# A change to a kernel

A Trainium2 kernel in Tile. Each change is traced through the code before it is run; then its result is given, and at the end why.

## The inputs

From the reference program:

~~~python
D_MODEL = 1024
BATCH = 1
SEQ = 256
DEPTH = 2
MEM_LEN = 256
SSM_WIDTH = D_MODEL // 2
SSM_GROUP = 16
SSM_GROUPS = SSM_WIDTH // SSM_GROUP
SSM_STATE = 64
DIFF_WIDTH = D_MODEL - SSM_WIDTH
DIFF_HEADS = 4
DIFF_V_DIM = DIFF_WIDTH // DIFF_HEADS
DIFF_QK_DIM = DIFF_V_DIM // 2
MIX_WIDTH = SSM_WIDTH + DIFF_WIDTH
IN_PROJ_WIDTH = SSM_WIDTH + 3 * DIFF_WIDTH
XATTN_HEADS = 4
XATTN_HEAD_DIM = D_MODEL // XATTN_HEADS
D_FF = ((8 * D_MODEL // 3 + 127) // 128) * 128
NUM_BUCKETS = 32
MAX_DISTANCE = 128
Q_BLOCK = 128
EPS = 1e-6
kernel_name = "hybrid_s5_diffattn_macaron_decoder"
~~~

The reference program's inputs, by name, type and shape:

~~~text
x: float32 [1, 256, 1024]
mem: float32 [1, 256, 1024]
rel_bias: float32 [32, 4]
ffn1_norm: float32 [2, 1024]
ffn1_w_gate: float32 [2, 1024, 2816]
ffn1_w_up: float32 [2, 1024, 2816]
ffn1_w_down: float32 [2, 2816, 1024]
mix_norm: float32 [2, 1024]
w_in: float32 [2, 1024, 2048]
ssm_lambda_re: float32 [2, 32, 64]
ssm_lambda_im: float32 [2, 32, 64]
ssm_b_re: float32 [2, 32, 64, 16]
ssm_b_im: float32 [2, 32, 64, 16]
ssm_c_re: float32 [2, 32, 16, 64]
ssm_c_im: float32 [2, 32, 16, 64]
ssm_d: float32 [2, 32, 16]
ssm_log_dt: float32 [2, 32]
ssm_w_glu: float32 [2, 512, 1024]
ssm_b_glu: float32 [2, 1024]
ssm_out_norm: float32 [2, 512]
diff_lambda_q1: float32 [2, 64]
diff_lambda_k1: float32 [2, 64]
diff_lambda_q2: float32 [2, 64]
diff_lambda_k2: float32 [2, 64]
diff_subln: float32 [2, 128]
w_out: float32 [2, 1024, 1024]
xattn_norm: float32 [2, 1024]
mem_norm: float32 [2, 1024]
xattn_wq: float32 [2, 1024, 1024]
xattn_wkv: float32 [2, 1024, 2048]
xattn_wo: float32 [2, 1024, 1024]
ffn2_norm: float32 [2, 1024]
ffn2_w_gate: float32 [2, 1024, 2816]
ffn2_w_up: float32 [2, 1024, 2816]
ffn2_w_down: float32 [2, 2816, 1024]
final_norm: float32 [1024]
~~~

## The kernel

This version passes the check below. Parts that the changes do not touch are left out, as marked.

~~~python
import heapq
import math
from contextlib import ExitStack, contextmanager
import numpy as np
import concourse.bass as bass
import concourse.tile as tile
from concourse import mybir
from concourse.masks import make_identity
F32 = mybir.dt.float32
F32R = mybir.dt.float32r
BF16 = mybir.dt.bfloat16
I32 = mybir.dt.int32
AF = mybir.ActivationFunctionType
ALU = mybir.AluOpType
AX = mybir.AxisListType
L = 2
D = 1024
T = 256
DFF = 2816
NCH = DFF // 256
EPS = 1e-6
NGAIN = 45
GOFF = {"ffn1": 0, "mix": 8, "xattn": 16, "mem": 24, "ffn2": 32, "ssm": 40, "sub": 44}
MAGIC = 12582912.0
NUM_BUCKETS = 32
MAX_DISTANCE = 128
NEG = -1.0e30
LAG = 2
N_RAW = 4
N_W = 5
N_S4 = 12
N_T5 = 3
LEAD = 4.0
STEP = 1.28
MARGIN = 0.2
BURST = 0.8
GAP = 0.01
WARM = (8, 6)
ACCW = 0.8
TPW = 0.3
MMW = 0.8
START = (22.0, 34.0)
def rel_bucket(n):
    n = np.maximum(n, 0)
    half = NUM_BUCKETS // 2
    nf = np.maximum(n, 1).astype(np.float32)
    large = half + (
        np.log(nf / np.float32(half)) / np.float32(math.log(MAX_DISTANCE / half)) * np.float32(NUM_BUCKETS - half)
    ).astype(np.int32)
    return np.where(n < half, n, np.minimum(large, NUM_BUCKETS - 1))
def host_constants():
    oh = np.zeros((33, 384), np.float32)
    for x in range(383):
        rel = 255 - x
        oh[int(rel_bucket(np.array(rel))) if rel >= 0 else 32, x] = 1.0
    cst = np.zeros((128, 144), np.float32)
    cst[:, 0:64] = np.arange(64, dtype=np.float32)
    cst[:, 65:128] = 1.0
    for e in range(2):
        cst[64 * e:64 * e + 16, 128:144] = np.eye(16, dtype=np.float32)
    return oh, cst
def stream_plan():
    plan = []
    for l in range(L):
        def ffn(nm):
            for j in range(NCH):
                for kp in range(4):
                    plan.append((nm + "_gu", l, 4 * j + kp, "A", (nm, l, 2 * kp), 4 if j == 0 and len(plan) >= 4 else 1))
                if j >= LAG:
                    for f in range(2):
                        plan.append((nm + "_dn", l, 2 * (j - LAG) + f, "B", None, 1))
            for n in range(2 * (NCH - LAG), 2 * NCH):
                plan.append((nm + "_dn", l, n, "B", None, 2 * LAG))
        def chunk(nm, c, norm, skew):
            for kp in range(4):
                plan.append((nm, l, 4 * c + kp, "A", (norm, l, 2 * kp), skew))
        ffn("ffn1")
        for c in range(4):
            chunk("w_in", c, "mix", 4 if c == 0 else 1)
        for c in range(3):
            chunk("wkv", c, "mem", 1)
        for k in range(4):
            plan.append(("w_glu", l, k, "B", None, 4))
        for k in (4, 5, 6, 7, 0, 1, 2, 3):
            plan.append(("w_out", l, k, "B", ("ssm", l, k) if k < 4 else ("sub", l, 0), 4))
        for c in range(2):
            chunk("wq", c, "xattn", 4 if c == 0 else 1)
        chunk("wkv", 3, "mem", 1)
        for k in range(8):
            plan.append(("wo", l, k, "B", None, 4))
        ffn("ffn2")
    need, at, i = [], 0.0, 0
    while i < len(plan):
        n = plan[i][5]
        need += [at + STEP * k for k in range(n)]
        at += 2 * STEP * n
        i += n
    return plan, need
class Task:
    def __init__(self, gen, now):
        self.gen, self.t, self.done, self.waiters = gen, now, False, []
        self.pe = -1.0
class Clock:
    def __init__(self, nc):
        self.nc = nc
        self.now = 0.0
        self.busy = {"act": 0.0, "dve": 0.0, "pool": 0.0}
        self.heap = []
        self.seq = 0
        self.main = Task(None, 0.0)
        self.cur = self.main
        self.table = None
    def spawn(self, gen, at=None):
        t = Task(gen, self.now if at is None else at)
        self.push(t, t.t)
        return t
    def push(self, task, wake):
        self.seq += 1
        heapq.heappush(self.heap, (wake, self.seq, task))
    def resume(self, task):
        prev, self.cur = self.cur, task
# ... lines 122 to 139 left out
        self.cur = prev
    @contextmanager
    def aside(self):
        t = self.cur.t
        yield
        self.cur.t = t
    def run_due(self):
        now = self.now
        while self.heap and self.heap[0][0] <= now and self.now - now < BURST:
            self.resume(heapq.heappop(self.heap)[2])
    def wait(self, *tasks):
        for task in tasks:
            while not task.done:
                wake, _, x = heapq.heappop(self.heap)
                self.now = max(self.now, wake)
                self.resume(x)
    def step_idle(self):
        wake, _, x = heapq.heappop(self.heap)
        self.now = max(self.now, wake)
        self.resume(x)
    def drain(self):
        while self.heap:
            wake, _, x = heapq.heappop(self.heap)
            self.now = max(self.now, wake)
            self.resume(x)
    def engine(self, e, cost):
        t = self.cur
        start = max(self.busy[e], t.t + 0.13)
        self.busy[e] = start + cost
        t.t = start + cost
    def pe(self, cost):
        t = self.cur
        if t is not self.main and t.t > t.pe:
            self.now = max(self.now, t.t + 0.13)
        self.now += cost
        t.t = t.pe = max(t.t, self.now)
def width(ap):
    n = 1
    for s in ap.shape[1:]:
        n *= s
    return n
class Vector:
    def __init__(self, clock):
        self.c, self.e = clock, clock.nc.vector
    def _run(self, name, n, rate, *a, **k):
        r = getattr(self.e, name)(*a, **k)
        self.c.engine("dve", n * rate + 0.07)
        return r
    def tensor_tensor(self, out, *a, **k):
        return self._run("tensor_tensor", width(out), 1.04e-3, out, *a, **k)
    def scalar_tensor_tensor(self, out, *a, **k):
        return self._run("scalar_tensor_tensor", width(out), 1.04e-3, out, *a, **k)
    def tensor_tensor_scan(self, out, *a, **k):
        return self._run("tensor_tensor_scan", width(out), 1.04e-3, out, *a, **k)
    def tensor_scalar(self, out, *a, **k):
        return self._run("tensor_scalar", width(out), 0.52e-3, out, *a, **k)
    def tensor_copy(self, out, *a, **k):
        return self._run("tensor_copy", width(out), 0.52e-3, out, *a, **k)
    def memset(self, out, *a, **k):
        return self._run("memset", width(out), 0.3e-3, out, *a, **k)
    def reciprocal(self, out, *a, **k):
        return self._run("reciprocal", width(out), 1.04e-3, out, *a, **k)
    def tensor_reduce(self, out, in_, **k):
        return self._run("tensor_reduce", width(in_), 1.04e-3, out, in_, **k)
class Scalar:
    def __init__(self, clock):
        self.c, self.e = clock, clock.nc.scalar
    def activation(self, out, in_, func, **k):
        r = self.e.activation(out, in_, func, **k)
        cost = width(in_) * 0.833e-3 + 0.095 + (0.093 if k.get("accum_out") is not None else 0.0)
        if func not in (AF.Copy, AF.Square) and func != self.c.table:
            self.c.table = func
            cost += 1.28
        self.c.engine("act", cost)
        return r
    def dma_start(self, *a, **k):
        r = self.e.dma_start(*a, **k)
        self.c.engine("act", 0.05)
        self.c.cur.t += 2.2
        return r
class Pool:
    def __init__(self, clock):
        self.c, self.e = clock, clock.nc.gpsimd
    def __getattr__(self, name):
        f = getattr(self.e, name)
        def g(out, *a, **k):
            r = f(out, *a, **k)
            if name == "dma_start":
                self.c.engine("pool", 1.0)
                self.c.cur.t += 2.5
            else:
                self.c.engine("pool", width(out) * 2.2e-3 + 0.2)
            return r
        return g
class Tensor:
    def __init__(self, clock):
        self.c, self.e = clock, clock.nc.tensor
    def matmul(self, out, lhsT, rhs, **k):
        r = self.e.matmul(out, lhsT, rhs, **k)
        n = width(out)
        cost = n / 2400.0 + 0.0025
        if lhsT.dtype == F32:
            cost *= 4
            if lhsT.shape[0] <= 64:
                cost /= 2
        self.c.pe(max(cost, 0.027))
        return r
    def transpose(self, out, in_, ident):
        r = self.e.transpose(out, in_, ident)
        self.c.pe(0.109)
        return r
class Trunk:
    def __init__(self, ctx, tc, io):
        self.tc, self.io = tc, io
        self.c = Clock(tc.nc)
        self.v, self.a, self.g, self.p = Vector(self.c), Scalar(self.c), Pool(self.c), Tensor(self.c)
        P = lambda name, bufs, **kw: ctx.enter_context(tc.tile_pool(name=name, bufs=bufs, **kw))
        self.const = P("const", 1)
        self.xp = P("xp", 2)
        self.rawp = P("raw", N_RAW)
        self.hip = P("hi", N_W)
        self.lop = P("lo", N_W)
        self.tab = P("tab", 1)
        self.s4 = P("s4", N_S4)
        self.zp = P("zp", 4)
        self.gp = P("gp", 2)
        self.tp5 = P("tp5", N_T5)
        self.jp = P("jp", 1)
        self.sm = P("sm", 4)
        self.sp1 = P("sp1", 1)
        self.acc = P("acc", 4, space=bass.MemoryType.PSUM)
        self.mm = P("mm", 2, space=bass.MemoryType.PSUM)
        self.tp = P("tp", 2, space=bass.MemoryType.PSUM)
        self.dram = P("dram", 1, space=bass.MemoryType.DRAM)
        self.plan, self.need = stream_plan()
        self.main = 0.0
        self.upos = self.nload = self.nsplit = self.nfree = 0
        self.raw, self.w = {}, {}
        self.stream = Task(None, 0.0)
        self.nacc = self.nmm = 0
        self.accfree = [0.0, 0.0]
        self.mmfree = [0.0, 0.0]
        self.tpfree, self.tpown = [0.0, 0.0], {}
    def s4t(self, shape, dt=F32, name="s4"):
        return self.s4.tile(shape, dt, tag="s4", name=name)
    def t5t(self, name):
        return self.tp5.tile([128, 512], F32, tag="t5", name=name)
    def small(self, n, name):
        return self.sm.tile([128, n], F32, tag=f"{name}{n}", name=name)
    def tpt(self):
        p = self.tp.tile([128, 512], F32, tag="tp", name="tp")
        self.tpown[id(p)] = (p, len(self.tpfree))
        self.tpfree.append(math.inf)
        return p
    def tp_done(self, p):
        self.tpfree[self.tpown.pop(id(p))[1]] = self.c.cur.t
    def tp_wait(self):
        while self.tpfree[-2] + TPW > self.c.now:
            yield max(self.c.now + 0.01, min(self.tpfree[-2] + TPW, self.c.now + 0.3))
    def mmt(self):
        c = self.c
        while self.nmm >= 2 or (c.heap and c.heap[0][0] + MMW <= self.mmfree[0] > c.now + MMW):
            c.step_idle()
        self.mmfree.pop(0)
        self.nmm += 1
        return self.mm.tile([128, 512], F32, tag="mm", name="mm")
    def acct(self):
        assert self.nacc < 2
        self.nacc += 1
        self.accfree.pop(0)
        return [self.acc.tile([128, 512], F32, tag="acc", name="acc") for _ in range(2)]
    def acc_done(self):
        self.nacc -= 1
        self.accfree.append(self.c.cur.t)
    def mm_done(self):
        self.nmm -= 1
        self.mmfree.append(self.c.cur.t)
    def acc_wait(self):
        while self.nacc >= 2 or self.accfree[0] + ACCW > self.c.now:
            yield self.c.now + 0.25 if self.nacc >= 2 else self.accfree[0] + ACCW
    def acc_main(self):
        while self.nacc >= 2:
            self.c.step_idle()
        return self.acct()
    def xt(self):
        return [self.xp.tile([128, 8, 128], F32R, tag=k, name=k) for k in ("xh", "xl")]
    def copy(self, out, in_, scale=1.0):
        self.a.activation(out, in_, AF.Copy, scale=scale)
    def split(self, hi, lo, src):
        self.a.activation(hi, src, AF.Copy)
        self.v.tensor_tensor(lo, src, hi.bitcast(F32), op=ALU.subtract)
    def rstd(self, r, ssq, n, wd):
        self.g.tensor_scalar(r, ssq, 1.0 / wd, EPS, op0=ALU.mult, op1=ALU.add)
        self.g.tensor_tensor(r, r, self.mhalf[:, 0:n], op=ALU.pow)
    def square_sum(self, src, acc):
        j = self.jp.tile([128, 1024], BF16, tag="junk", name="junk")
        self.a.activation(j[:, 0:width(src)], src, AF.Square, accum_out=acc)
    def transpose4(self, src, cols):
        p = self.tpt()
        for i, c in enumerate(cols):
            self.p.transpose(p[:, 128 * i:128 * i + 128], src[:, c:c + 128], self.ident)
        return p
    def fork(self, *gens):
        return [self.c.spawn(g, self.c.cur.t) for g in gens]
    def feed(self, least=-1):
        c = self.c
        prev, c.cur = c.cur, self.stream
        n = len(self.plan)
        while self.nsplit < 2 * n:
            u, q = divmod(self.nsplit, 2)
            if u >= self.nfree + N_W or (u > least and self.need[u] + q * STEP / 2 > self.main + LEAD):
                break
            self.split_next()
        c.cur = prev
    def split_next(self):
        u, q = divmod(self.nsplit, 2)
        self.load_to(u + 1)
        self.split_unit(u, q)
        self.nsplit += 1
        self.load_to(u + N_RAW + q)
    def load_to(self, m):
        while self.nload < min(m, len(self.plan)):
            r = self.rawp.tile([128, 1024], F32, tag="raw", name="raw")
            self.tc.nc.sync.dma_start(r, self.io["wst"][self.nload])
            self.raw[self.nload] = r
            self.nload += 1
    def split_unit(self, i, q):
        kind, gain = self.plan[i][3:5]
        if q == 0:
            hi = self.hip.tile([128, 1024], F32R, tag="hi", name="whi")
            lo = self.lop.tile([128, 1024], F32R, tag="lo", name="wlo")
# ... lines 371 to 386 left out
    def unit(self, expect):
        i = self.upos
        assert self.plan[i][0] == expect, (i, self.plan[i], expect)
        self.upos += 1
        self.feed(i)
        while self.nsplit < 2 * i + 2:
            self.c.step_idle()
            self.feed(i)
        return self.w.pop(i)
    def free_unit(self):
        self.nfree += 1
    def tick(self, ready):
        self.feed()
        self.c.run_due()
        self.c.now = max(self.c.now, ready + 0.13)
        self.main += STEP / 2
    def mm_a(self, ps, x, w, kt0, first, last):
        for i in range(2):
            self.tick(w[2 + i])
            self.mm_half(ps, x, w, kt0, i, first, last)
    def mm_half(self, ps, x, w, kt0, i, first, last):
        xh, xl = x
        wh, wl = w[:2]
        s = slice(512 * i, 512 * i + 512)
        k = kt0 + i
        self.p.matmul(ps, xh[:, k, :], wh[:, s], start=first and i == 0, stop=False)
        self.p.matmul(ps, xh[:, k, :], wl[:, s], start=False, stop=False)
        self.p.matmul(ps, xl[:, k, :], wh[:, s], start=False, stop=last and i == 1)
    def mm_b(self, acc, xh, xl, w, first, last, halves=(0, 1)):
        wh, wl = w[:2]
        for n in halves:
            self.tick(w[2 + n])
            s = slice(512 * n, 512 * n + 512)
            for p, (a, b) in enumerate(((xh, wh), (xh, wl), (xl, wh))):
                self.p.matmul(acc[n], a, b[:, s], start=first and p == 0, stop=last and p == 2)
    def project(self, name, x, evac, preps=None):
        self.c.run_due()
        ps = [self.mmt(), self.mmt()]
# ... lines 425 to 449 left out
        ps = [self.mmt(), self.mmt()]
        self.x = [self.xt(), self.xt()]
        def tr(t, n):
            p = self.transpose4(self.h[t], [512 * n + 128 * i for i in range(4)])
            o = [a[:, 4 * n:4 * n + 4, :].rearrange("p a b -> p (a b)") for a in self.x[t]]
            self.split(o[0], o[1], p)
            self.tp_done(p)
        def mm(t, k):
            u, q = divmod(k, 2)
            self.main += STEP / 2
            self.mm_half(ps[t], self.x[t], self.w[u], 2 * u, q, k == 0, False)
        def stat(t):
            c.cur = Task(None, c.now)
            self.row_stat(t)
            c.cur = c.main
# ... lines 465 to 468 left out
        def warm(n):
            for _ in range(n):
                self.p.matmul(pz[:, 0:256], z[:, 0:128], z, start=True, stop=True)
# ... lines 472 to 521 left out
    def prep(self, t, acc, coef):
# ... lines 523 to 530 left out
        for n in range(2):
            self.c.cur.t = t0[n]
            yield
            yield from self.tp_wait()
            p = self.transpose4(h, [512 * n + 128 * i for i in range(4)])
            o = [a[:, 4 * n:4 * n + 4, :].rearrange("p a b -> p (a b)") for a in x]
# ... lines 537 to 541 left out
    def row_stat(self, t):
        ssq = self.small(1, "ssq")
        self.r[t] = self.small(1, "rstd")
        self.square_sum(self.h[t], ssq)
        self.rstd(self.r[t], ssq, 1, D)
        self.rt[t] = self.c.cur.t
# ... lines 548 to 553 left out
        def mean(n):
            self.v.tensor_scalar(ms[:, n:n + 1], ssq[:, n:n + 1], 1.0 / D, ms[:, n - 1:n] if n else EPS, op0=ALU.mult, op1=ALU.add)
        def gain(s):
            self.v.tensor_tensor(q[:, s], h[:, s], self.fn[:, s], op=ALU.mult)
        def residual(n):
            s = parts[n]
            a = acc[s.start // 512][:, s.start % 512:s.start % 512 + s.stop - s.start]
            self.v.scalar_tensor_tensor(h[:, s], a, coef, h[:, s], op0=ALU.mult, op1=ALU.add)
            self.square_sum(h[:, s], ssq[:, n:n + 1])
        def gain(s):
            self.v.tensor_tensor(q[:, s], h[:, s], self.fn[:, s], op=ALU.mult)
        def mean(n):
            self.v.tensor_scalar(ms[:, n:n + 1], ssq[:, n:n + 1], 1.0 / D, ms[:, n - 1:n] if n else EPS, op0=ALU.mult, op1=ALU.add)
# ... lines 567 to 585 left out
    def ffn(self, nm, preps, tail):
        bank = {}
        gT = {}
        accs = None
        def evac(j):
            def f(t, ps):
                c = self.c
                if j:
                    yield tasks[j - 1][t]
                c.cur.t = max(c.cur.t, self.rt[t])
                sg = self.gp.tile([128, 256], F32, tag="sg", name="sg")
                g = self.gp.tile([128, 256], F32, tag="g", name="g")
                self.a.activation(sg, ps[:, 0:256], AF.Silu, scale=self.r[t])
                self.v.scalar_tensor_tensor(g, ps[:, 256:512], self.r[t], sg, op0=ALU.mult, op1=ALU.mult)
                self.mm_done()
                yield
                if j not in bank:
                    yield from self.tp_wait()
                    bank[j] = self.tpt()
                    n = 0
                else:
                    n = 1
                p = bank[j]
                for f in range(2):
                    o = f * 256 + t * 128
                    self.p.transpose(p[:, o:o + 128], g[:, f * 128:f * 128 + 128], self.ident)
                if n == 1:
                    hl = self.s4t([128, 2, 512], F32R, name="gT")
                    self.split(hl[:, 0, :], hl[:, 1, :], p)
                    self.tp_done(p)
                    gT[j] = hl
            return f
        def xs(j, f, t):
            o = f * 256 + t * 128
            return gT[j][:, 0, o:o + 128], gT[j][:, 1, o:o + 128]
# ... lines 621 to 640 left out
    def exp_acc(self, out, x, n):
        v = self.v
        k, r, q = (self.sp1.tile([128, n], F32, tag=f"e{i}{n}", name="ex") for i in "krq")
        e = self.sp1.tile([128, n], I32, tag=f"ei{n}", name="ei")
# ... lines 645 to 659 left out
    def round_(self, out, x):
        self.v.tensor_scalar(out, x, MAGIC, None, op0=ALU.add)
        yield
        self.v.tensor_scalar(out, out, -MAGIC, None, op0=ALU.add)
        yield
    def ssm_tables(self, l, tb):
        v, a, g, io = self.v, self.a, self.g, self.io
        t16 = lambda nm: self.sp1.tile([128, 16], F32, tag="p_" + nm, name=nm)
        def cmul(ore, oim, ar, ai, br, bi, t1, t2):
            v.tensor_tensor(ore, ar, br, op=ALU.mult)
            v.tensor_tensor(oim, ar, bi, op=ALU.mult)
            yield
            v.tensor_tensor(t1, ai, bi, op=ALU.mult)
            v.tensor_tensor(t2, ai, br, op=ALU.mult)
            yield
            v.tensor_tensor(ore, ore, t1, op=ALU.subtract)
            v.tensor_tensor(oim, oim, t2, op=ALU.add)
            yield
        p = self.sp1.tile([128, 3, 16], F32, tag="sp", name="sp")
# ... lines 679 to 684 left out
        dc = self.sp1.tile([128, 16], F32, tag="dc", name="dc")
# ... lines 686 to 714 left out
        cs_t = self.tab.tile([128, 2, 1024], F32, tag="tC", name="rot")
        d_t = self.tab.tile([128, 2, 1024], F32, tag="tD", name="dt")
# ... lines 717 to 734 left out
        a.activation(cs, x1, AF.Sin, bias=self.halfpi, scale=-1.0)
# ... lines 736 to 738 left out
        pw = self.sp1.tile([128, 2, 16, 5], F32, tag="pw", name="pw")
# ... lines 740 to 747 left out
        pr = self.sp1.tile([128, 2, 16, 4], F32, tag="pr", name="pr")
# ... lines 749 to 751 left out
        f = self.sp1.tile([128, 2, 16], F32, tag="fz", name="fz")
# ... lines 753 to 770 left out
        yield
        bb = self.s4t([128, 2, 2, 16, 16], name="bbar")
        gf = lambda z: z.unsqueeze(2).to_broadcast([128, 16, 16])
        yield from cmul(bb[:, 0, 0], bb[:, 0, 1], gf(f[:, 0, :]), gf(f[:, 1, :]), b[:, 0, 0], b[:, 0, 1], bb[:, 1, 0], bb[:, 1, 1])
        vv = [self.s4t([128, 16, 4, 16], name="V") for _ in range(2)]
        tmp = [self.s4t([128, 16, 4, 16], name="Vt") for _ in range(2)]
        pj = lambda r: pr[:, r].unsqueeze(3).to_broadcast([128, 16, 4, 16])
        bh = lambda r: bb[:, 0, r].unsqueeze(2).to_broadcast([128, 16, 4, 16])
        yield from cmul(vv[0], vv[1], pj(0), pj(1), bh(0), bh(1), *tmp)
        vt = self.tab.tile([128, 16, 2, 64], F32, tag="tA", name="VT")
        tb["vt"] = vt
        for q in range(4):
            yield from self.tp_wait()
            ps = self.tpt()
            for i in range(8):
                m, ri = 4 * q + i // 2, i % 2
                for e in range(2):
                    s = slice(64 * e, 64 * e + 64)
                    self.p.matmul(ps[s, 64 * i:64 * i + 64], vv[ri][s, m].rearrange("p j h -> p (j h)"),
                                  self.ident[s, s], start=True, stop=True)
            self.copy(vt[:, 4 * q:4 * q + 4].rearrange("p m r x -> p (m r x)"), ps)
            self.tp_done(ps)
            yield
        w = self.tab.tile([128, 2, 16, 5, 16], F32, tag="tB", name="W")
        tb["w"] = w
        tmp = self.s4t([128, 2, 16, 16], name="Wt")
        cr, ci = b[:, 1, 0], b[:, 1, 1]
        for k in range(5):
            gk = lambda r: pw[:, r, :, k].unsqueeze(2).to_broadcast([128, 16, 16])
            wr, wi = w[:, 0, :, k, :], w[:, 1, :, k, :]
            v.tensor_tensor(wr, cr, gk(0), op=ALU.mult)
# ... lines 802 to 808 left out
            yield
        ks = self.s4t([128, 16, 4, 16], name="ks")
        for q in range(2):
            yield from self.tp_wait()
            ps = self.tpt()
            for i in range(8):
                m = 8 * q + i
                if i == 4:
                    yield self.c.now + GAP
                for e in range(2):
                    s = slice(64 * e, 64 * e + 64)
                    o = ps[64 * e:64 * e + 16, 64 * i:64 * i + 64]
                    for r in range(2):
                        self.p.matmul(o, bb[s, 0, r, m, :], w[s, r, m, 0:4, :].rearrange("p k h -> p (k h)"),
                                      start=r == 0, stop=r == 1)
            for e in range(2):
                s = slice(64 * e, 64 * e + 16)
                self.copy(ks[s, 8 * q:8 * q + 8].rearrange("p m j h -> p (m j h)"), ps[s, :])
            self.tp_done(ps)
            yield
        dd = self.s4t([128, 16, 16], name="dd")
        for e in range(2):
            s = slice(64 * e, 64 * e + 16)
            v.tensor_tensor(dd[s], dc[s].unsqueeze(2).to_broadcast([16, 16, 16]),
                            self.cst[s, 128:144].unsqueeze(1).to_broadcast([16, 16, 16]), op=ALU.mult)
            v.tensor_tensor(ks[s, :, 0, :], ks[s, :, 0, :], dd[s], op=ALU.add)
            yield
# ... lines 836 to 841 left out
    def mixer(self, l, preps, tb, tables, tail):
        v, c = self.v, self.c
        vt = w = cs = dtt = None
        qk = []
        vz = [None, None]
        st = {}
        mx = [None, None]
        def z_copy(ps, t):
            c.cur.t = max(c.cur.t, self.rt[t])
            z = self.zp.tile([128, 512], F32, tag="z", name="z")
            self.copy(z, ps, scale=self.r[t])
            self.mm_done()
            return z
        def ssm_evac(t, ps):
            if t == 0:
                st["uq"] = self.s4t([128, 4, 256], name="uq")
            z = z_copy(ps, t)
            for gh in range(2):
                r0 = gh * 64 + t * 32
                self.a.dma_start(st["uq"][r0:r0 + 32], z[:, gh * 256:gh * 256 + 256])
            return
            yield
        def qk_evac(i):
            def f(t, ps):
                if i:
                    yield qt[t]
                if t == 0:
                    qk.append(self.s4t([128, 4, 256], name="qkT"))
                z = z_copy(ps, t)
                yield
                yield from self.tp_wait()
                p = self.transpose4(z, [0, 128, 256, 384])
                self.copy(qk[i][:, :, t * 128:t * 128 + 128], p.rearrange("p (a b) -> p a b", a=4))
                self.tp_done(p)
            return f
        def v_evac(t, ps):
            yield kt[t]
            vz[t] = z_copy(ps, t)
        def ssm_states(z_tasks):
            yield z_tasks[0]
            yield z_tasks[1]
            for x in tables:
                yield x
            vt, w, cs, dtt = tb["vt"], tb["w"], tb["cs"], tb["dtt"]
            uq = st["uq"]
            up = self.s4t([128, 16, 4, 16], name="up")
            self.copy(up.rearrange("p g j h -> p j g h"), uq.rearrange("p j (g h) -> p j g h", h=16))
            yield
            upf = up.rearrange("p g j h -> p (g j h)")
            u_t = st["u"] = self.s4t([128, 1024], name="U")
            for b in range(2):
                yield from self.tp_wait()
                p = self.transpose4(upf, [512 * b + 128 * k for k in range(4)])
                self.copy(u_t[:, 512 * b:512 * b + 512], p)
                self.tp_done(p)
            yield
            yield from self.acc_wait()
            RI = [self.acct(), self.acct()]
            for ri in range(2):
                for gh in range(2):
                    yield c.now + GAP
                    for pp in range(8):
                        m = 8 * gh + pp
                        for e in range(2):
                            s = slice(64 * e, 64 * e + 64)
                            self.p.matmul(RI[ri][gh][s, 64 * pp:64 * pp + 64], vt[s, m, ri, :],
                                          u_t[s, 128 * pp + 64 * gh:128 * pp + 64 * gh + 64], start=True, stop=True)
            yield
            C, S, Dk = cs[:, 0, :], cs[:, 1, :], dtt[:, 0, :]
            p1, p2, p3 = (self.s4t([128, 1024], name="p") for _ in range(3))
            tt = lambda o, x, y, op: v.tensor_tensor(o, x, y, op=op)
            def rot(o, src, by):
                for gh in range(2):
                    z = slice(512 * gh, 512 * gh + 512)
                    tt(o[:, z], src[gh], by[:, z], ALU.mult)
            R, I = RI
            rot(p1, R, C)
# ... lines 919 to 926 left out
            n = 1023
            y_i = self.s4t([128, 1024], name="p")
            tt(p3, p3, p2, ALU.subtract)
            yield
# ... lines 931 to 936 left out
            v.memset(xr[:, 0:1], 0.0)
            s1 = slice(1, 1024)
            tt(xr[:, s1], y_r[:, s1], C[:, 0:n], ALU.mult)
            tt(p3[:, s1], y_i[:, s1], S[:, 0:n], ALU.mult)
# ... lines 941 to 947 left out
        def ssm_out(states):
            yield states
            w, dtt = tb["w"], tb["dtt"]
            u_t = st["u"]
            xr, xi = st["x"]
            yield from self.acc_wait()
            yp = self.acct()
            tm = dtt[:, 1, :].rearrange("p (m x) -> p m x", m=16)
            for pp in range(8):
                yield c.now + GAP
                for part in range(3):
                    for gh in range(2):
                        m = 8 * gh + pp
                        for e in range(2):
                            s = slice(64 * e, 64 * e + 64)
                            o = yp[e][64 * gh:64 * gh + 64, 64 * pp:64 * pp + 64]
                            if part == 0:
                                x, y = u_t[s, 128 * pp + 64 * gh:128 * pp + 64 * gh + 64], tm[s, m, :]
                            else:
                                x = (xr, xi)[part - 1][s, 64 * m:64 * m + 64]
                                y = w[s, part - 1, m, 1:5, :].rearrange("p k h -> p (k h)")
                            self.p.matmul(o, x, y, start=part == 0, stop=part == 2)
            yg = self.s4t([128, 4, 8, 2, 16], name="yg")
            for e in range(2):
                self.a.activation(yg[:, :, :, e, :].rearrange("p i g h -> p g i h"),
                                  yp[e].rearrange("p (g i h) -> p g i h", g=8, i=4), AF.Gelu_apprx_tanh)
            self.acc_done()
            yield
            yt = st["y"] = [self.s4t([128, 4, 256], F32R, name="yT") for _ in range(2)]
            ygf = yg.rearrange("p i g e h -> p (i g e h)")
            for pb in range(2):
                yield from self.tp_wait()
                p = self.transpose4(ygf, [256 * i + 128 * pb for i in range(4)])
                pv = p.rearrange("p (i g c) -> p i g c", i=4, g=2)
                o = [x.rearrange("p (g b) (c i) -> p b i g c", b=2, i=4)[:, pb] for x in yt]
                self.split(o[0], o[1], pv)
                self.tp_done(p)
        def attn(t, deps, vdeps):
            for d in deps:
                yield d
            qT, kT = qk
            W = 128 * (t + 1)
            aT = self.s4t([128, 4, 2, 128], name="aT")
            b0 = 128 * (1 - t)
            for hp in range(2):
# ... lines 993 to 1022 left out
                yield
                yield from self.tp_wait()
                p = self.tpt()
                for hh in range(2):
# ... lines 1027 to 1035 left out
            for d in vdeps:
                yield d
            yield from self.tp_wait()
            o = self.tpt()
            for h in range(4):
# ... lines 1041 to 1056 left out
            if mx[t] is None:
                mx[t] = self.xt()
            yield from self.tp_wait()
            p = self.transpose4(on, [0, 128, 256, 384])
            o = [b[:, 4:8, :].rearrange("p a b -> p (a b)") for b in mx[t]]
            self.split(o[0], o[1], p)
            self.tp_done(p)
        def key_evac(ch, after):
            def f(t, ps):
                if ch == 1:
                    for x in after:
                        yield x
                z = self.zp.tile([128, 512], F32, tag="z", name="z")
                self.copy(z, ps, scale=self.rmem[t])
                self.mm_done()
                yield
                for x in after:
                    yield x
                if t == 0:
                    if ch == 0:
                        k = self.tab.tile([128, 2, 4, 256], F32R, tag="tA", name="kTm")
                        self.kT.append([k[:, 0], k[:, 1]])
                    else:
                        self.kT.append([self.s4t([128, 4, 256], F32R, name="kTm") for _ in range(2)])
                yield from self.tp_wait()
                p = self.transpose4(z, [0, 128, 256, 384])
                o = [x[:, :, t * 128:t * 128 + 128] for x in self.kT[ch]]
                self.split(o[0], o[1], p.rearrange("p (a b) -> p a b", a=4))
                self.tp_done(p)
            return f
        def glu_out(t, acc):
# ... lines 1088 to 1106 left out
            yield
            yield from self.tp_wait()
            p = self.transpose4(vl, [0, 128, 256, 384])
            o = [b[:, 0:4, :].rearrange("p a b -> p (a b)") for b in mx[t]]
# ... lines 1111 to 1118 left out
        at = [c.spawn(attn(t, qt + kt, vk)) for t in range(2)]
# ... lines 1120 to 1124 left out
        self.vv = [None, None]
# ... lines 1126 to 1137 left out
    def val_evac(self, ch, tag, after):
        def f(t, ps):
            for x in after:
                yield x
            if t == 0:
                self.vv[ch] = self.tab.tile([128, 2, 2, 512], F32R, tag=tag, name="vc")
            hi, lo = self.vv[ch][:, 0, t, :], self.vv[ch][:, 1, t, :]
            self.copy(hi, ps, scale=self.rmem[t])
            self.v.scalar_tensor_tensor(lo, ps, self.rmem[t], hi.bitcast(F32), op0=ALU.mult, op1=ALU.subtract)
            self.mm_done()
        return f
    def cross(self, l, preps, tail):
        v, c = self.v, self.c
        q = [self.tab.tile([128, 8, 256], F32R, tag=k, name="qTc") for k in ("tB", "tD")]
        def q_evac(ch):
            def f(t, ps):
                c.cur.t = max(c.cur.t, self.rt[t])
                z = self.zp.tile([128, 512], F32, tag="z", name="z")
                self.copy(z, ps, scale=self.r[t])
                self.mm_done()
                yield
                yield from self.tp_wait()
                p = self.transpose4(z, [0, 128, 256, 384])
                o = [x[:, 4 * ch:4 * ch + 4, t * 128:t * 128 + 128] for x in q]
                self.split(o[0], o[1], p.rearrange("p (a b) -> p a b", a=4))
                self.tp_done(p)
# ... lines 1164 to 1166 left out
        def scores(t, ch, dep):
# ... lines 1168 to 1198 left out
            if pT[ch] is None:
                pT[ch] = [self.s4t([128, 4, 256], F32R, name="pT") for _ in range(2)]
            yield from self.tp_wait()
            tp = self.transpose4(pb, [0, 128, 256, 384])
            o = [x[:, :, t * 128:t * 128 + 128] for x in pT[ch]]
# ... lines 1204 to 1209 left out
        vv = self.vv
        ox = [None, None]
        def o_evac(ch, o):
            ox[ch] = [self.s4t([128, 4, 256], F32R, name="oT") for _ in range(2)]
            for hh in range(2):
                dst = [x[:, 2 * hh:2 * hh + 2, :].rearrange("p b q -> p (b q)") for x in ox[ch]]
                self.split(dst[0], dst[1], o[hh])
            self.acc_done()
            return
            yield
# ... lines 1220 to 1251 left out
    def setup(self):
        nc, io, c = self.tc.nc, self.io, self.const
        g = self.g
        self.gains = c.tile([128, L * NGAIN], F32, name="gains")
        self.h = [c.tile([128, 1024], F32, name=f"h{t}") for t in range(2)]
        nc.scalar.dma_start(self.gains, io["gains"])
        lo, hi = slice(0, 512), slice(512, 1024)
        self.raw = {u: self.rawp.tile([128, 1024], F32, tag="raw", name="raw") for u in range(2)}
        self.nload = 2
        xin = lambda t, s: nc.sync.dma_start(self.h[t][:, s], io["x"][128 * t:128 * t + 128, s])
        win = lambda u, s: nc.sync.dma_start(self.raw[u][:, s], io["wst"][u][:, s])
        xin(0, lo)
        win(0, lo)
# ... lines 1265 to 1271 left out
        self.ident = c.tile([128, 128], F32, name="ident")
        make_identity(nc, self.ident)
        self.mhalf = c.tile([128, 4], F32, name="mhalf")
        g.memset(self.mhalf, -0.5)
        self.halfpi = c.tile([128, 1], F32, name="halfpi")
        g.memset(self.halfpi, math.pi / 2)
        self.cst = c.tile([128, 144], F32, name="cst")
        self.nlam = c.tile([128, L], F32, name="nlam")
        self.bias = c.tile([128, 4, 256], F32, name="bias")
# ... lines 1281 to 1284 left out
        self.rmem = [None, None]
        g.dma_start(self.cst, io["cst"])
        for l in range(L):
            s = l * NGAIN + GOFF["sub"]
            f = 1.0 - (0.8 - 0.6 * math.exp(-0.3 * l))
            g.tensor_scalar(self.gains[:, s:s + 1], self.gains[:, s:s + 1], f, None, op0=ALU.mult)
    def setup_bias(self):
        g, io = self.g, self.io
        tbl = self.sp1.tile([33, 4], F32, tag="tbl", name="tbl")
        oh = self.s4t([33, 384], name="oh")
        g.memset(tbl[32:33, :], NEG)
        g.dma_start(tbl[0:32, :], io["rel_bias"])
        g.dma_start(oh, io["oh"])
        scr = self.dram.tile([128, 4, 384], F32, name="scr")
        yield
        for h in range(4):
            yield from self.tp_wait()
            p = self.tpt()
            self.p.matmul(p[:, 0:384], tbl[:, h:h + 1].to_broadcast([33, 128]), oh, start=True, stop=True)
            sk = self.t5t("sk")
            self.v.tensor_copy(sk[:, 0:384], p[:, 0:384])
            self.tp_done(p)
            yield
            g.dma_start(scr[:, h, :], sk[:, 0:384])
            yield
        src = bass.AP(tensor=scr.tensor, offset=scr.offset + 127, ap=[[4 * 384 - 1, 128], [384, 4], [1, 256]])
        g.dma_start(self.bias, src)
    def setup_lam(self):
        v = self.v
        q, d = self.t5t("lq"), self.t5t("lqd")
        self.g.dma_start(q, self.io["lq"].to_broadcast([128, 512]))
        yield
        qv = q.rearrange("p (l a b d) -> p (l a) b d", l=2, a=2, b=2)
        dv = d[:, 0:256].rearrange("p (a d) -> p a d", a=4)
        v.tensor_tensor(dv, qv[:, :, 0, :], qv[:, :, 1, :], op=ALU.mult)
        s, e = self.small(4, "lam"), self.small(4, "lame")
        v.tensor_reduce(s, dv, axis=AX.X, op=ALU.add)
        yield from self.exp_acc(e, s, 4)
        for l in range(L):
            o = self.nlam[:, l:l + 1]
            v.tensor_tensor(o, e[:, 2 * l + 1:2 * l + 2], e[:, 2 * l:2 * l + 1], op=ALU.subtract)
            v.tensor_scalar(o, o, -(0.8 - 0.6 * math.exp(-0.3 * l)), None, op0=ALU.add)
    def setup_mem(self, t):
        m = self.s4t([128, 1024], name="mem")
        self.g.dma_start(m, self.io["mem"][t * 128:t * 128 + 128, :])
        yield
        ssq = self.const.tile([128, 1], F32, name=f"ssqm{t}")
        r = self.rmem[t] = self.const.tile([128, 1], F32, name=f"rmem{t}")
# ... lines 1333 to 1335 left out
        x = self.mx[t] = [self.const.tile([128, 8, 128], F32R, name=f"mem{k}{t}") for k in range(2)]
        for n in range(2):
            yield from self.tp_wait()
            p = self.transpose4(m, [512 * n + 128 * i for i in range(4)])
            o = [b[:, 4 * n:4 * n + 4, :].rearrange("p a b -> p (a b)") for b in x]
            self.split(o[0], o[1], p)
            self.tp_done(p)
            yield
    def setup_rest(self):
        yield from self.setup_mem(0)
        yield from self.setup_mem(1)
        yield from self.setup_bias()
        yield from self.setup_lam()
    def chain(self, *gens):
        for x in gens:
            yield from x
    def run(self):
# ... lines 1353 to 1371 left out
        assert self.upos == len(self.plan) == self.nfree
def trace(tc, io):
    with ExitStack() as ctx:
        k = Trunk(ctx, tc, io)
        with tc.manual_schedule():
            k.run()
def lay_out(a):
    f = {k: np.asarray(v) for k, v in a.items()}
    def type_a(w):
        n = w.shape[1] // 512
        return w.reshape(4, 2, 128, n, 512).transpose(3, 0, 2, 1, 4).reshape(n * 4, 128, 1024)
    def type_b(w):
        return w.reshape(-1, 128, 1024)
    groups = {}
    for l in range(L):
        for nm in ("ffn1", "ffn2"):
            g = f[nm + "_w_gate"][l].reshape(D, NCH, 1, 256)
            u = f[nm + "_w_up"][l].reshape(D, NCH, 1, 256)
            groups[nm + "_gu", l] = type_a(np.concatenate([g, u], axis=2).reshape(D, 2 * DFF))
            groups[nm + "_dn", l] = type_b(f[nm + "_w_down"][l])
        groups["w_in", l] = type_a(f["w_in"][l])
# ... lines 1393 to 1396 left out
        groups["w_out", l] = type_b(f["w_out"][l])
    wst = np.concatenate([groups[s, l][n:n + 1] for s, l, n, _, _, _ in stream_plan()[0]], axis=0)
    col = lambda v: v.reshape(-1, 128).T
    gains = np.concatenate(
        [col(f[k][l]) for l in range(L)
         for k in ("ffn1_norm", "mix_norm", "xattn_norm", "mem_norm", "ffn2_norm", "ssm_out_norm", "diff_subln")], axis=1)
    gp = lambda v: v.reshape(L, 16, 2, 64).transpose(0, 2, 3, 1).reshape(L, 128, 16)
    s5p = np.stack([gp(f["ssm_lambda_re"]), gp(f["ssm_lambda_im"]),
                    gp(np.repeat(f["ssm_log_dt"][:, :, None], 64, axis=2))], axis=2)
    bt = lambda v: v.reshape(L, 16, 2, 64, 16).transpose(0, 2, 3, 1, 4).reshape(L, 128, 16, 16)
    ct = lambda v: v.reshape(L, 16, 2, 16, 64).transpose(0, 2, 4, 1, 3).reshape(L, 128, 16, 16)
    s5b = np.stack([bt(f["ssm_b_re"]), bt(f["ssm_b_im"])], axis=2)
    s5c = np.stack([ct(f["ssm_c_re"]), ct(f["ssm_c_im"])], axis=2)
    s5d = f["ssm_d"].reshape(L, 16, 2, 16).transpose(0, 2, 3, 1)
    lq = np.stack([f["diff_lambda_q1"], f["diff_lambda_k1"], f["diff_lambda_q2"], f["diff_lambda_k2"]], axis=1).reshape(1, 512)
    oh, cst = host_constants()
    out = dict(x=f["x"].reshape(T, D), mem=f["mem"].reshape(T, D), wst=wst, gains=gains, s5p=s5p, s5b=s5b, s5c=s5c, s5d=s5d,
               lq=lq, rel_bias=f["rel_bias"], b_glu=f["ssm_b_glu"], final_norm=f["final_norm"].reshape(1, D), oh=oh, cst=cst)
    return {k: np.ascontiguousarray(v) for k, v in out.items()}
def kernel(**inputs):
    import concourse.bacc as _bacc
    from concourse.bass_utils import run_bass_kernel_spmd as _run
    nc = _bacc.Bacc("TRN2", target_bir_lowering=False, num_devices=1)
    arrays, io = {}, {}
    for name, a in lay_out(inputs).items():
        arrays[f"in_{name}"] = a
        io[name] = nc.dram_tensor(f"in_{name}", a.shape, mybir.dt.from_np(a.dtype), kind="ExternalInput").ap()
    io["out"] = nc.dram_tensor("out_h", (T, D), F32, kind="ExternalOutput").ap()
    with tile.TileContext(nc) as tc:
        trace(tc, io)
    r = _run(nc, [arrays], core_ids=[0])
    return r.results[0]["out_h"].reshape(1, T, D)
~~~

## The check

Each version is built for the chip and then run in the instruction-level simulator with its race detector on. The run must end, and the outputs must be finite and agree with the reference within bounds. A version can fail by a data race, a semaphore race, a deadlock, NaN or inf, wrong values, a read of memory that it has not written, or a refusal by the build. The simulator fills memory that was never written with NaN and refuses most reads of bytes that still belong to an earlier tile. Tile gives a tile its slot at its first write; tiles of one tag take their slots in the order in which the code first writes them, while other ready work may be reordered; a deadlock over slots is found when the kernel is built.

## Change 1, to the kernel above

~~~diff
--- before.py
+++ after.py
@@ -49,16 +49,17 @@
     ).astype(np.int32)
     return np.where(n < half, n, np.minimum(large, NUM_BUCKETS - 1))
 def host_constants():
-    oh = np.zeros((33, 384), np.float32)
-    for x in range(383):
-        rel = 255 - x
-        oh[int(rel_bucket(np.array(rel))) if rel >= 0 else 32, x] = 1.0
     cst = np.zeros((128, 144), np.float32)
     cst[:, 0:64] = np.arange(64, dtype=np.float32)
     cst[:, 65:128] = 1.0
     for e in range(2):
         cst[64 * e:64 * e + 16, 128:144] = np.eye(16, dtype=np.float32)
-    return oh, cst
+    return cst
+def bias_layout(table):
+    rel = 128 + np.arange(128)[:, None] - np.arange(256)[None, :]
+    b = table[rel_bucket(rel)]
+    b = np.where(rel[:, :, None] >= 0, b, np.float32(NEG))
+    return b.transpose(0, 2, 1)
 def stream_plan():
     plan = []
     for l in range(L):
@@ -777,18 +778,15 @@
         pj = lambda r: pr[:, r].unsqueeze(3).to_broadcast([128, 16, 4, 16])
         bh = lambda r: bb[:, 0, r].unsqueeze(2).to_broadcast([128, 16, 4, 16])
         yield from cmul(vv[0], vv[1], pj(0), pj(1), bh(0), bh(1), *tmp)
-        vt = self.tab.tile([128, 16, 2, 64], F32, tag="tA", name="VT")
+        vt = self.tab.tile([128, 8, 2, 128], F32, tag="tA", name="VT")
         tb["vt"] = vt
         for q in range(4):
             yield from self.tp_wait()
             ps = self.tpt()
-            for i in range(8):
-                m, ri = 4 * q + i // 2, i % 2
-                for e in range(2):
-                    s = slice(64 * e, 64 * e + 64)
-                    self.p.matmul(ps[s, 64 * i:64 * i + 64], vv[ri][s, m].rearrange("p j h -> p (j h)"),
-                                  self.ident[s, s], start=True, stop=True)
-            self.copy(vt[:, 4 * q:4 * q + 4].rearrange("p m r x -> p (m r x)"), ps)
+            for i in range(4):
+                k, ri = 2 * q + i // 2, i % 2
+                self.p.transpose(ps[:, 128 * i:128 * i + 128], vv[ri][:, 2 * k:2 * k + 2].rearrange("p m j h -> p (m j h)"), self.ident)
+            self.copy(vt[:, 2 * q:2 * q + 2].rearrange("p m r x -> p (m r x)"), ps)
             self.tp_done(ps)
             yield
         w = self.tab.tile([128, 2, 16, 5, 16], F32, tag="tB", name="W")
@@ -817,7 +815,7 @@
                     yield self.c.now + GAP
                 for e in range(2):
                     s = slice(64 * e, 64 * e + 64)
-                    o = ps[64 * e:64 * e + 16, 64 * i:64 * i + 64]
+                    o = ps[64 * (m % 2):64 * (m % 2) + 16, 128 * (i // 2) + 64 * e:128 * (i // 2) + 64 * e + 64]
                     for r in range(2):
                         self.p.matmul(o, bb[s, 0, r, m, :], w[s, r, m, 0:4, :].rearrange("p k h -> p (k h)"),
                                       start=r == 0, stop=r == 1)
@@ -884,10 +882,13 @@
                 yield x
             vt, w, cs, dtt = tb["vt"], tb["w"], tb["cs"], tb["dtt"]
             uq = st["uq"]
-            up = self.s4t([128, 16, 4, 16], name="up")
-            self.copy(up.rearrange("p g j h -> p j g h"), uq.rearrange("p j (g h) -> p j g h", h=16))
-            yield
-            upf = up.rearrange("p g j h -> p (g j h)")
+            up = self.s4t([128, 4, 2, 2, 4, 16], name="up")
+            for e in range(2):
+                for a in range(2):
+                    self.copy(up[:, :, e, a].rearrange("p k j h -> p j k h"),
+                              uq.rearrange("p j (k a e h) -> p j k a e h", a=2, e=2, h=16)[:, :, :, a, e])
+            yield
+            upf = up.rearrange("p k e a j h -> p (k e a j h)")
             u_t = st["u"] = self.s4t([128, 1024], name="U")
             for b in range(2):
                 yield from self.tp_wait()
@@ -904,8 +905,9 @@
                         m = 8 * gh + pp
                         for e in range(2):
                             s = slice(64 * e, 64 * e + 64)
-                            self.p.matmul(RI[ri][gh][s, 64 * pp:64 * pp + 64], vt[s, m, ri, :],
-                                          u_t[s, 128 * pp + 64 * gh:128 * pp + 64 * gh + 64], start=True, stop=True)
+                            z = slice(64 * (m % 2), 64 * (m % 2) + 64)
+                            self.p.matmul(RI[ri][gh][s, 64 * pp:64 * pp + 64], vt[z, m // 2, ri, s],
+                                          u_t[z, 256 * (pp // 2) + 128 * e + 64 * gh:256 * (pp // 2) + 128 * e + 64 * gh + 64], start=True, stop=True)
             yield
             C, S, Dk = cs[:, 0, :], cs[:, 1, :], dtt[:, 0, :]
             p1, p2, p3 = (self.s4t([128, 1024], name="p") for _ in range(3))
@@ -962,7 +964,9 @@
                             s = slice(64 * e, 64 * e + 64)
                             o = yp[e][64 * gh:64 * gh + 64, 64 * pp:64 * pp + 64]
                             if part == 0:
-                                x, y = u_t[s, 128 * pp + 64 * gh:128 * pp + 64 * gh + 64], tm[s, m, :]
+                                z = slice(64 * (m % 2), 64 * (m % 2) + 64)
+                                k = 256 * (pp // 2) + 128 * e + 64 * gh
+                                x, y = u_t[z, k:k + 64], tm[z, 2 * (m // 2) + e, :]
                             else:
                                 x = (xr, xi)[part - 1][s, 64 * m:64 * m + 64]
                                 y = w[s, part - 1, m, 1:5, :].rearrange("p k h -> p (k h)")
@@ -1289,26 +1293,9 @@
             f = 1.0 - (0.8 - 0.6 * math.exp(-0.3 * l))
             g.tensor_scalar(self.gains[:, s:s + 1], self.gains[:, s:s + 1], f, None, op0=ALU.mult)
     def setup_bias(self):
-        g, io = self.g, self.io
-        tbl = self.sp1.tile([33, 4], F32, tag="tbl", name="tbl")
-        oh = self.s4t([33, 384], name="oh")
-        g.memset(tbl[32:33, :], NEG)
-        g.dma_start(tbl[0:32, :], io["rel_bias"])
-        g.dma_start(oh, io["oh"])
-        scr = self.dram.tile([128, 4, 384], F32, name="scr")
-        yield
-        for h in range(4):
-            yield from self.tp_wait()
-            p = self.tpt()
-            self.p.matmul(p[:, 0:384], tbl[:, h:h + 1].to_broadcast([33, 128]), oh, start=True, stop=True)
-            sk = self.t5t("sk")
-            self.v.tensor_copy(sk[:, 0:384], p[:, 0:384])
-            self.tp_done(p)
-            yield
-            g.dma_start(scr[:, h, :], sk[:, 0:384])
-            yield
-        src = bass.AP(tensor=scr.tensor, offset=scr.offset + 127, ap=[[4 * 384 - 1, 128], [384, 4], [1, 256]])
-        g.dma_start(self.bias, src)
+        self.g.dma_start(self.bias, self.io["bias"])
+        return
+        yield
     def setup_lam(self):
         v = self.v
         q, d = self.t5t("lq"), self.t5t("lqd")
@@ -1407,11 +1394,11 @@
     ct = lambda v: v.reshape(L, 16, 2, 16, 64).transpose(0, 2, 4, 1, 3).reshape(L, 128, 16, 16)
     s5b = np.stack([bt(f["ssm_b_re"]), bt(f["ssm_b_im"])], axis=2)
     s5c = np.stack([ct(f["ssm_c_re"]), ct(f["ssm_c_im"])], axis=2)
-    s5d = f["ssm_d"].reshape(L, 16, 2, 16).transpose(0, 2, 3, 1)
+    s5d = f["ssm_d"].reshape(L, 8, 2, 2, 16).transpose(0, 2, 4, 1, 3).reshape(L, 2, 16, 16)
     lq = np.stack([f["diff_lambda_q1"], f["diff_lambda_k1"], f["diff_lambda_q2"], f["diff_lambda_k2"]], axis=1).reshape(1, 512)
-    oh, cst = host_constants()
+    cst = host_constants()
     out = dict(x=f["x"].reshape(T, D), mem=f["mem"].reshape(T, D), wst=wst, gains=gains, s5p=s5p, s5b=s5b, s5c=s5c, s5d=s5d,
-               lq=lq, rel_bias=f["rel_bias"], b_glu=f["ssm_b_glu"], final_norm=f["final_norm"].reshape(1, D), oh=oh, cst=cst)
+               lq=lq, bias=bias_layout(f["rel_bias"]), b_glu=f["ssm_b_glu"], final_norm=f["final_norm"].reshape(1, D), cst=cst)
     return {k: np.ascontiguousarray(v) for k, v in out.items()}
 def kernel(**inputs):
     import concourse.bacc as _bacc
~~~

### Trace

1. The hunks in order.
- `host_constants` loses `oh`; new `bias_layout` builds the bias on the host, shape [128, 4, 256].
- `ssm_tables`, VT: `vt` (tag "tA") becomes [128, 8, 2, 128]; sixteen 64-wide identity matmuls per q become four full transposes into one "tp" bank.
- `ssm_tables`, ks: output `o` moves to partitions 64*(m%2) and columns 128*(i//2)+64*e; the operands stay on `s`.
- `ssm_states`, `up`: six-dim tile (tag "s4"), four copies.
- `ssm_states`, state matmuls: operands move to `z`, the output stays on `s` of `RI[ri][gh]`.
- `ssm_out`, part 0: operands move to `z`; the output `yp[e]` is unchanged.
- `setup_bias`: one DMA; `tbl`, `oh`, `scr`, four "tp" tiles and four "t5" tiles go.
- `lay_out`: `s5d` reordered; `bias` replaces `rel_bias` and `oh`.

2. Bias. The old read took element 127 + p*(1536-1) + 384h + c, so x = 127 - p + c and rel = 255 - x = 128 + p - c. The new `rel = 128 + p - c` matches. `table[rel_bucket(rel)]` is [128, 256, 4], masked with NEG where rel < 0, transposed to [128, 4, 256], the shape of `self.bias`. The removed block's `tp_wait`, `tpt` and `tp_done` leave in matched sets, so `tpfree` stays balanced. The DMA writes all of `self.bias`; its reader in attn is left out.

3. VT. `vv[ri]` is [128 = (e, n), m, j, h]. The input `vv[ri][:, 2*k:2*k+2]` is 128 contiguous columns (a, j, h), a = m%2. The fp32 transpose yields partitions 64a + 16j + h and columns (e, n). For q=0: (k, ri) = (0,0), (0,1), (1,0), (1,1) at columns 0, 128, 256, 384. For q=3: k = 6, 7. The copy order "(m r x)" matches, all 512 columns are written, and the tile is still 8 KiB per partition. Every transpose uses the full array.

4. `up` and `u_t`. The old group index inside a half was g = 2pp + e; with pp = 2k + a, g = 4k + 2a + e, which is the split "(k a e h)" of `uq`'s 256 columns. The four copies cover all (e, a), each an access of [128, 4, 4, 16] on ScalarE, SBUF to SBUF. Flat block B = 2k + e holds 128 columns (a, j, h). After `transpose4`, `u_t[64a + (j,h), 128*(2k+e) + 64gh + chunk]`, which is `256*(pp//2) + 128*e + 64*gh`. For gh=1, pp=7, e=1: columns 960 to 1024, in bounds. Since m = 8gh + pp, m%2 = pp%2, so `z` selects the right a.

5. State matmul values. `vt[z, m//2, ri, s]` is [64, 64] for group (m, e); both operands start on `z`; the output partitions `s` are the states of e. The product equals the old one.

6. ks and D values. For q=0: i=0 (m=0) writes partitions 0:16, columns 0:64 (e=0) and 64:128 (e=1); i=1 writes partitions 64:80, same columns; i=7 writes 64:80, columns 384:512. Both copied ranges are fully written. So `ks[64a + h, 8q + 2(i//2) + e]`, and 8q + 2(i//2) = 2(m//2), the index in `tm[z, 2*(m//2)+e, :]`. `s5d` with g = 4k + 2a + e becomes [a, h, (k, e)], the same index. The load of `dc` and the path from `ks` to `dtt[:, 1]` are left out. Each r=0, r=1 pair is adjacent, so no `start=True` clears an open group; finished data survives because only bits are cleared. The values agree.

7. Do the ks matmuls collide in PSUM? The Trainium skill, "TensorE: Matmul & The Clock Gate", says the row tile comes from the operands' start partition and the column tile from the output's, and that matmuls on different row groups run concurrently; start and end are in program order, but they overlap. K = 64 here, so e=0 is row tile 0 and e=1 is row tile 64.
Old code: e=0 wrote quadrant 0, e=1 wrote quadrant 2 of `ps`; each quadrant had one row tile.
New code, q=0, i=0: e=0, r=0,1 come from row 0 into partitions 0:16, columns 0:64. Next on TensorE, e=1, r=0,1 come from row 64 into partitions 0:16, columns 64:128. Same bank, same quadrant 0, different row tile, back to back. For i=1 the same pair hits quadrant 2; i=7 of q=1 likewise. That is 16 such pairs per layer.
What orders them? All operands `bb` and `w` are ready beforehand. The `yield self.c.now + GAP` at i == 4 adds no wait and lies between values of i, not between the two e. Tile gives two TensorE instructions queue order only, which does not cover two row tiles writing one bank. The Trainium skill, "PSUM — Partial Sum Buffer", states that two TensorE writes from different row tiles of one tiling mode into one bank × quadrant raise the collision error at four or more fp32 columns per matmul; these write 64, and disjoint columns do not help. Nothing closes this: a PSUM bank conflict.

8. State matmuls, same question. For gh=0: pp=0 uses z = 0:64 and writes `RI[ri][0]` partitions 0:64 (e=0), then 64:128 (e=1). pp=1 uses z = 64:128 and writes partitions 0:64, then 64:128, of the same bank. The pp=0, e=0 and pp=1, e=0 matmuls share quadrants 0-1 from rows 0 and 64, one short matmul apart with no wait. Before, the row equalled the output half. This is a second site, through pp=6 to 7.

9. `ssm_out`. Before, bank `yp[e]` was only written from row 64e. Now part 0 comes from row 64(m%2), parts 1 and 2 from row 64e. For pp=0, e=1: part 0 from row 0 into `yp[1]` partitions 0:64, then part 1 from row 64 accumulates on the same bytes four matmuls later. For pp=1, e=0 the mirror case hits `yp[0]`. A third site, with more distance.

10. Build legality. Operand pairs share start partitions 0 or 64, outputs start at 0 or 64, so the tile positions are allowed ones. Tile sizes are unchanged (`up` 4 KiB), and fewer "tp", "t5" and "s4" tiles are taken.

11. Weighing. The index algebra holds in every printed line, so wrong values from layout are unlikely. The three cross-row-tile writes are unordered on every schedule. `ssm_states` waits on `tables`, so the ks block of layer 0 is met first, at i=0 between e=0 and e=1; steps 8 and 9 follow. The forecast is a failure by PSUM bank conflict, reported as a data race; a refusal at build for the same pattern is the lesser alternative.

Verdict before the run: it fails with a data race (chance of passing: 17 in 100).

### Result

The version failed with a data race.

~~~text
PsumBankConflict: PSUM bank conflict (core 0): PE WRITE(tp_1781) and the earlier PE WRITE(tp_1781) both use PSUM bank 7, partitions 0-31, and nothing orders them: the earlier instruction is PE instruction #759 and engine PE is only synchronized with PE instructions through #740. PSUM collision: two Tensor Engine matmuls from different row tiles (stationary operands at SBUF partitions 0 and 64, tiling mode 64x32) write the same PSUM bank quadrant (partitions 0-15 and 0-15) without ordering. The PE array runs different row tiles of one tiling mode concurrently; on trn2 this is NRT error 1004 (PSUM_COLLISION) at 4 or more fp32 columns per matmul and silently wrong sums at 1-2 columns.
Prior Instruction I-1783 :  PE Matmult out=[dt.float32@tp_1781_set:[[512, 16], [1, 64]]] in=[dt.float32@W_1522_set+1280:[[2560, 64], [1, 64]], dt.float32@bbar_1265_set+256:[[1024, 64], [1, 16]]] start_tensor_calc=False stop_tensor_calc=True tile_size=(64, 32) tile_position=(0, 0) 
Current Instruction I-1784 :  PE Matmult out=[dt.float32@tp_1781_set+64:[[512, 16], [1, 64]]] in=[dt.float32@W_1522_set+163840:[[2560, 64], [1, 64]], dt.float32@bbar_1265_set+65536:[[1024, 64], [1, 16]]] start_tensor_calc=True stop_tensor_calc=False tile_size=(64, 32) tile_position=(64, 0) 
~~~

## Why change 1 failed

Another version passed the same check. Against the failing version (the hunks that bear on the fault; 7 others are left out):

~~~diff
--- before.py
+++ after.py
@@ -815,7 +817,7 @@
                     yield self.c.now + GAP
                 for e in range(2):
                     s = slice(64 * e, 64 * e + 64)
-                    o = ps[64 * (m % 2):64 * (m % 2) + 16, 128 * (i // 2) + 64 * e:128 * (i // 2) + 64 * e + 64]
+                    o = ps[64 * e:64 * e + 16, 64 * i:64 * i + 64]
                     for r in range(2):
                         self.p.matmul(o, bb[s, 0, r, m, :], w[s, r, m, 0:4, :].rearrange("p k h -> p (k h)"),
                                       start=r == 0, stop=r == 1)
@@ -905,9 +904,8 @@
                         m = 8 * gh + pp
                         for e in range(2):
                             s = slice(64 * e, 64 * e + 64)
-                            z = slice(64 * (m % 2), 64 * (m % 2) + 64)
-                            self.p.matmul(RI[ri][gh][s, 64 * pp:64 * pp + 64], vt[z, m // 2, ri, s],
-                                          u_t[z, 256 * (pp // 2) + 128 * e + 64 * gh:256 * (pp // 2) + 128 * e + 64 * gh + 64], start=True, stop=True)
+                            self.p.matmul(RI[ri][gh][s, 64 * pp:64 * pp + 64], vt[s, m, ri, :],
+                                          u_t[s, 128 * pp + 64 * gh:128 * pp + 64 * gh + 64], start=True, stop=True)
             yield
             C, S, Dk = cs[:, 0, :], cs[:, 1, :], dtt[:, 0, :]
             p1, p2, p3 = (self.s4t([128, 1024], name="p") for _ in range(3))
@@ -964,9 +962,7 @@
                             s = slice(64 * e, 64 * e + 64)
                             o = yp[e][64 * gh:64 * gh + 64, 64 * pp:64 * pp + 64]
                             if part == 0:
-                                z = slice(64 * (m % 2), 64 * (m % 2) + 64)
-                                k = 256 * (pp // 2) + 128 * e + 64 * gh
-                                x, y = u_t[z, k:k + 64], tm[z, 2 * (m // 2) + e, :]
+                                x, y = u_t[s, 128 * pp + 64 * gh:128 * pp + 64 * gh + 64], tm[s, m, :]
                             else:
                                 x = (xr, xi)[part - 1][s, 64 * m:64 * m + 64]
                                 y = w[s, part - 1, m, 1:5, :].rearrange("p k h -> p (k h)")
~~~

The fault is the changed `ks` output in `ssm_tables`: `o = ps[64 * (m % 2):64 * (m % 2) + 16, 128 * (i // 2) + 64 * e:...]`, while the operands `bb[s, ...]` and `w[s, ...]` stay on `s = slice(64 * e, 64 * e + 64)`. For m = 0, I-1783 (e=0, r=1, `tile_position=(0, 0)`) writes partitions 0-15, columns 0:64. I-1784 (e=1, r=0, `tile_position=(64, 0)`; offsets 163840 = 64×2560, 65536 = 64×1024) writes partitions 0-15, columns 64:128, in the same bank 7, with no wait between.

The rule, given alike by the message and by the Trainium skill, "PSUM — Partial Sum Buffer": two TensorE writes from different row tiles of one tiling mode into one bank × quadrant must be ordered, and disjoint columns do not help.

The repair restores `ps[64 * e:64 * e + 16, 64 * i:64 * i + 64]`: row tile 0 writes only partitions 0-15, row tile 64 only 64-79. That separation protected the same matmul line in the passing kernel, and it cures the fault. The `z` operands in `ssm_states` and `ssm_out` are also gone from the passing version; whether they conflict was not run. A chip would be harmed: at 64 fp32 columns that page reports error 1004.

The trace in hindsight. Step 7 decided it: it named the i=0 pair, e=0 from row 0 then e=1 from row 64 into partitions 0:16, which is I-1783 and I-1784. Steps 2 and 6 rested partly on left-out lines: the reader of `self.bias` in attn, the load of `dc` and the path from `ks` to `dtt[:, 1]`. The result settles step 11's doubt: the build accepted the kernel and the simulator stopped it in the `ks` block. The sites of steps 8 and 9 and the value checks of steps 2 to 6 stay not run; the passing version has neither site.

To carry over. When a change moves the PSUM output partitions or the operand partitions of matmuls with K below 128, list for each bank × quadrant which row tiles (operand start partitions) write it. Two different row tiles of one tiling mode with no wait or explicit drain between them collide in one bank × quadrant even on disjoint columns.
